# A change to a kernel

A Trainium2 kernel in Tile. Each change is traced through the code before it is run; then its result is given, and at the end why.

## The inputs

From the reference program:

~~~python
D_MODEL = 1024
BATCH = 1
SEQ = 1024
DEPTH = 2
N_MIXERS = 2
N_META = 16
POOL_WINDOWS = (2, 4, 8, 16)
N_POOL_GROUPS = len(POOL_WINDOWS)
POOL_GC = D_MODEL // N_POOL_GROUPS
HEAD_DIM = 64
N_HEADS = D_MODEL // (2 * HEAD_DIM)
V_DIM = 2 * HEAD_DIM
Q_BLOCK = 128
N_BUCKETS = 32
MAX_DISTANCE = 128
D_FF = ((8 * D_MODEL + 3 * 256 - 1) // (3 * 256)) * 256
N_POOL_LAYERS = (DEPTH + 1) // 2
N_ATTN_LAYERS = DEPTH // 2
RMS_EPS = 1e-6
NEG_INF = -1e30
kernel_name = "hybrid_pool_diffattn_swiglu"
_drawn_inputs = setup_inputs
def setup_inputs(seed: int = 0) -> dict:
    key = jax.random.key(seed)
    ks = jax.random.split(key, 20)
    f32 = jnp.float32
    nrm = lambda k, s, sc: jax.random.normal(k, s, f32) * sc
    D, F = D_MODEL, D_FF
    return {
        "x": nrm(ks[0], (BATCH, SEQ, D), 1.0),
        "meta_tokens": nrm(ks[1], (N_META, D), 1.0),
        "rel_bias": nrm(ks[2], (N_BUCKETS, N_HEADS), 0.5),
        "mix_norm_g": 1.0 + nrm(ks[3], (DEPTH, D), 0.05),
        "ffn_norm_g": 1.0 + nrm(ks[4], (DEPTH, D), 0.05),
        "pool_w": nrm(ks[5], (N_POOL_LAYERS, N_POOL_GROUPS, POOL_GC, POOL_GC), POOL_GC ** -0.5),
        "pool_scale": 1.0 + nrm(ks[6], (N_POOL_LAYERS, D), 0.1),
        "attn_w_qkv": nrm(ks[7], (N_ATTN_LAYERS, D, 3 * D), D ** -0.5),
        "attn_w_o": nrm(ks[8], (N_ATTN_LAYERS, D, D), D ** -0.5),
        "lambda_q1": nrm(ks[9], (N_ATTN_LAYERS, HEAD_DIM), 0.1),
        "lambda_k1": nrm(ks[10], (N_ATTN_LAYERS, HEAD_DIM), 0.1),
        "lambda_q2": nrm(ks[11], (N_ATTN_LAYERS, HEAD_DIM), 0.1),
        "lambda_k2": nrm(ks[12], (N_ATTN_LAYERS, HEAD_DIM), 0.1),
        "subln_g": 1.0 + nrm(ks[13], (N_ATTN_LAYERS, V_DIM), 0.05),
        "ffn_w_gate": nrm(ks[14], (DEPTH, D, F), D ** -0.5),
        "ffn_w_up": nrm(ks[15], (DEPTH, D, F), D ** -0.5),
        "ffn_w_down": nrm(ks[16], (DEPTH, F, D), F ** -0.5),
        "final_norm_g": 1.0 + nrm(ks[17], (D,), 0.05),
    }
def setup_inputs(seed=0):
    import zlib
    import numpy as np
    out = dict(_drawn_inputs(seed))
    spreads = {}
    factors = {}
    for name, (base, spread) in spreads.items():
        noise = np.random.default_rng([zlib.crc32(name.encode()), seed]).standard_normal(out[name].shape)
        drawn = base * np.exp(spread * noise) if base else spread * noise
        out[name] = __import__('jax').numpy.asarray(drawn.astype(out[name].dtype))
    for name, factor in factors.items():
        out[name] = (out[name] * factor).astype(out[name].dtype)
    return out
~~~

## The kernel

This version passes the check below. Parts that the changes do not touch are left out, as marked.

~~~python
import math
from contextlib import ExitStack
import numpy as np
import concourse.bass as bass
import concourse.tile as tile
from concourse import mybir
F32 = mybir.dt.float32
F32R = mybir.dt.float32r
AF = mybir.ActivationFunctionType
ALU = mybir.AluOpType
AX = mybir.AxisListType
P = 128
D = 1024
KT = D // P
N_META = 16
SEQ = 1024
L = SEQ + N_META
F = 2816
FT = F // P
NH = 8
HD = 64
WC = (348, 348, 344)
C0 = (0, 348, 696)
NCH = 3
WMAX = 348
HALO = 16
KB = 116
NKB = 9
NBUCK = 32
MAXDIST = 128
EPS = 1e-6
NEG = -1e30
LAMBDA_INIT = 0.8 - 0.6 * math.exp(-0.3 * 1)
BW = 240
NU = BW + P - 1
# ... lines 36 to 41 stand in the diff
        nc = self.nc
        self.const = ctx.enter_context(tc.tile_pool(name="const", bufs=1))
        self.xnp = ctx.enter_context(tc.tile_pool(name="xnp", bufs=6))
        self.wp = ctx.enter_context(tc.tile_pool(name="wp", bufs=4))
        self.psA = ctx.enter_context(tc.tile_pool(name="psA", bufs=2, space=bass.MemoryType.PSUM))
        self.psB = ctx.enter_context(tc.tile_pool(name="psB", bufs=4, space=bass.MemoryType.PSUM))
        c = self.const
        self.ident = c.tile([P, P], F32, name="ident")
        self.ones = c.tile([P, P], F32, name="ones")
        self.vec = c.tile([P, 49], F32, name="vec")
        self.eps = c.tile([P, 1], F32, name="eps")
        self.flip = c.tile([P, P], F32, name="flip")
# ... lines 54 to 59 stand in the diff
    def psb(self, nm):
# ... lines 61 to 67 stand in the diff
        nc.sync.dma_start(raw, src)
# ... lines 69 to 75 stand in the diff
        wh, wl = w
        xh, xl = x
# ... lines 78 to 124 stand in the diff
    def open_ffn_pools(self, ctx):
        tc = self.tc
        self.hp = ctx.enter_context(tc.tile_pool(name="hp", bufs=1, reuse_waits="tile"))
        self.dp = ctx.enter_context(tc.tile_pool(name="dp", bufs=4, reuse_waits="tile"))
        self.fp = ctx.enter_context(tc.tile_pool(name="fp", bufs=7, reuse_waits="tile"))
        self.tp = ctx.enter_context(tc.tile_pool(name="tp", bufs=2, reuse_waits="tile"))
    def mix_gen(self, c, mx, pw, r):
        nc = self.nc
        w = WC[c]
        h = self.hs[c]
        hr = self.xnp.tile([P, KT, WMAX + HALO], F32, tag="xx", name=f"hr_{c}")
# ... lines 136 to 140 left out
        src = {}
        def window(g):
            win = 2 << g
            eng = nc.gpsimd if g == 3 else nc.vector
# ... lines 145 to 166 left out
        for g in range(4):
# ... lines 168 to 175 left out
            for kk in range(2):
                k = 2 * g + kk
                t = x[:, kk, HALO : HALO + w]
                ph = self.fp.tile([P, WMAX], F32R, tag="ah", name=f"ph_{c}_{k}")
                pl = self.fp.tile([P, WMAX], F32R, tag="al", name=f"pl_{c}_{k}")
                nc.scalar.copy(ph[:, :w], t)
                eng = nc.gpsimd if kk and g < 3 else nc.vector
                eng.tensor_tensor(pl[:, :w], t, ph[:, :w].bitcast(F32), op=ALU.subtract)
                pp.append((ph[:, :w], pl[:, :w]))
            yield
            wv = [t.rearrange("p (g k n) -> p g k n", g=2, k=2) for t in pw[g // 2]]
            for mm in range(2):
                m = 2 * g + mm
                ps = self.psb(f"pm_{c}_{m}")
                for kk in range(2):
                    ww = [t[:, g % 2, kk, mm * P : mm * P + P] for t in wv]
# ... lines 192 to 198 stand in the diff
        def phase_a(f, c, g, u):
            a, b = rng[c]
            w = b - a
            xh, xl = xn[c]
            ps = self.psa(f"gu_{l}_{f}_{c}")
            for s, wt in ((0, g), (1, u)):
                for k in range(KT):
                    ww = [t[:, k * P : k * P + P] for t in wt]
# ... lines 207 to 215 stand in the diff
            nc.scalar.copy(ah[:, :w], at[:, :w])
            nc.vector.tensor_tensor(al[:, :w], at[:, :w], ah[:, :w].bitcast(F32), op=ALU.subtract)
            acts[f, c] = (ah[:, :w], al[:, :w])
        def phase_b(j, fs, c):
            a, b = rng[c]
            w = b - a
            h = self.hs[c]
            for m in range(KT):
                ps = self.psb(f"y_{l}_{j}_{c}_{m}")
                for i, f in enumerate(fs):
                    ww = [t[:, m * P : m * P + P] for t in down[f]]
                    self.mm3(ps[:, :w], ww, acts[f, c], i == 0, i == len(fs) - 1)
                nc.vector.tensor_tensor(h[:, m, a:b], h[:, m, a:b], ps[:, :w], op=ALU.add)
                yield
        def load_gu(f, eng=None):
            return (
                self.load_w(ap["gate"][l * FT + f], self.wp, f"g{l}_{f}", "w", eng),
                self.load_w(ap["up"][l * FT + f], self.wp, f"u{l}_{f}", "w", eng),
# ... lines 234 to 279 stand in the diff
        self.vdram = tc.dram_tile((NH, NU + 1), F32, name="vdram")
        self.lam = c.tile([P, 1], F32, name="lam")
        self.subg = c.tile([P, 1], F32, name="subg")
        with tc.tile_pool(name="su", bufs=1) as su:
            rb = su.tile([NBUCK + 1, NH], F32, name="rb")
            oh = su.tile([NBUCK + 1, NU + 1], F32, name="oh")
# ... lines 286 to 288 left out
            ps = self.psb("ps_bias")
            nc.tensor.matmul(ps[:NH, : NU + 1], rb, oh, start=True, stop=True)
            vs = su.tile([NH, NU + 1], F32, name="vs")
            nc.vector.tensor_copy(vs, ps[:NH, : NU + 1])
# ... lines 293 to 296 left out
            pr = su.tile([P, 2, HD], F32, name="pr")
# ... lines 298 to 303 left out
            nc.vector.scalar_tensor_tensor(self.lam, ex[:, 0:1], LAMBDA_INIT, ex[:, 1:2], op0=ALU.add, op1=ALU.subtract)
            nc.vector.tensor_scalar(self.subg, self.gcol("subg", 0), 1.0 - LAMBDA_INIT, None, op0=ALU.mult)
    def load_bias(self, h):
        raw = self.ap_pool.tile([P, BW], F32, tag="vt", bufs=2, name=f"braw_{h}")
        base = self.vdram[h : h + 1, :BW]
        src = bass.AP(tensor=base.tensor, offset=base.offset, ap=[[1, P], [1, BW]])
        self.nc.sync.dma_start(raw, src)
        ps = self.psb(f"bflip_{h}")
        self.nc.tensor.matmul(ps[:, :BW], self.flip, raw, start=True, stop=True)
        t = self.ap_pool.tile([P, BW], F32, tag="bias", name=f"bias_{h}")
        self.nc.scalar.copy(t, ps[:, :BW])
# ... lines 315 to 331 stand in the diff
        wt = s["w"][wi]
        if c == 1 and wi < 2:
            self.proj_w(h, s, wi + 1)
        a = N_META if (wi == 0 and c == 0) else 0
        b = WC[c]
        xh, xl = xn[c]
        ps = self.psb(f"pj_{h}_{wi}_{c}")
# ... lines 339 to 372 stand in the diff
        w = nk // nseg
        if nseg == 1:
            t = self.psa(f"s_{h}_{i}")
# ... lines 376 to 391 stand in the diff
        ssum = self.sp.tile([P, 2], F32, tag="ssum", name=f"ssum_{h}_{i}")
        E = []
        rs = self.sp.tile([P, 2], F32, tag="rs", name=f"rs_{h}_{i}")
        E = [None, None]
        for m in (1, 0):
            tail = main[m][:, nseg - 1, w - bw : w]
            nc.vector.tensor_tensor(tail, tail, bias, op=ALU.add)
            nm = negm[:, m : m + 1]
            nc.vector.tensor_reduce(nm, main[m], op=ALU.max, axis=AX.XY, negate=True)
            if k0:
                nm2 = self.sp.tile([P, 2], F32, tag="nm2", name=f"nm2_{h}_{m}")
# ... lines 403 to 409 stand in the diff
            if k0:
                s2 = self.sp.tile([P, 1], F32, tag="s2", name=f"s2_{h}_{m}")
                nc.scalar.activation(e[:, :k0], ovf[m], AF.Exp, bias=nm, accum_out=s2)
                nc.vector.tensor_tensor(sm, sm, s2, op=ALU.add)
            nc.vector.reciprocal(rs[:, m : m + 1], sm)
            if m:
                nc.vector.tensor_tensor(rs[:, 1:2], rs[:, 1:2], self.lam, op=ALU.mult)
                nc.gpsimd.tensor_scalar(e[:, :n], e[:, :n], rs[:, 1:2], 1.0, op0=ALU.mult, op1=ALU.mult)
            E[m] = e
        nc.vector.scalar_tensor_tensor(E[0][:, :n], E[0][:, :n], rs[:, 0:1], E[1][:, :n], op0=ALU.mult, op1=ALU.subtract)
        nb = -(-n // KB)
        end = min(nb * KB, L)
        if end > n:
            nc.gpsimd.memset(E[0][:, n:end], 0.0)
        return E[0]
    def flip_a(self, h, i, a):
# ... lines 426 to 433 stand in the diff
            for j, (kb, rows) in enumerate(grp):
                nc.tensor.transpose(pt[:rows, j, :], a[:, kb * KB : kb * KB + rows], self.ident)
            rows = grp[0][1]
            assert all(r == rows for _, r in grp)
            hv = ah[:rows, b0 : b0 + len(grp), :]
            nc.scalar.copy(hv, pt[:rows, : len(grp), :])
            nc.vector.tensor_tensor(al[:rows, b0 : b0 + len(grp), :], pt[:rows, : len(grp), :], hv.bitcast(F32), op=ALU.subtract)
        return ah, al
    def attend(self, h, s, i, aa, o8, ssq):
        nc = self.nc
# ... lines 444 to 462 stand in the diff
        nc.scalar.activation(sq, o8[:, i, :], AF.Square, accum_out=ssq[:, i : i + 1])
    def finish_head(self, h, o8, ssq):
        nc = self.nc
        st = self.sp.tile([P, 8], F32, tag="ost", name=f"ost_{h}")
        nc.scalar.activation(st, ssq, AF.Sqrt, bias=self.eps, scale=1.0 / (2 * HD))
        r8 = self.sp.tile([P, 8], F32, tag="r8", name=f"r8_{h}")
        nc.vector.reciprocal(r8, st)
        nc.gpsimd.tensor_tensor(o8, o8, r8.unsqueeze(2).to_broadcast([P, 8, P]), op=ALU.mult)
        return o8
    def store_head(self, h, o8, ox, rng):
        nc = self.nc
        if ox is None:
            oh = self.ap_pool.tile([P, SEQ], F32R, tag="oh", bufs=1, name=f"oh_{h}")
            ol = self.ap_pool.tile([P, SEQ], F32R, tag="ol", bufs=1, name=f"ol_{h}")
        for j in range(2):
            pt = self.psb(f"ot_{h}_{j}")
            for t in range(4):
                nc.tensor.transpose(pt[:, t * P : t * P + P], o8[:, 4 * j + t, :], self.ident)
            lo, hi = 512 * j, 512 * j + 512
            if ox is None:
                pieces = [(lo, hi, oh[:, lo:hi], ol[:, lo:hi])]
            else:
                pieces = []
                for c in range(NCH):
                    a, b = rng[c]
                    o = C0[c] + a - N_META
                    p0, p1 = max(lo, o), min(hi, o + b - a)
                    if p0 < p1:
                        pieces.append((p0, p1, *[t[:, NH - 1, a + p0 - o : a + p1 - o] for t in ox[c]]))
            for p0, p1, hv, lv in pieces:
                src = pt[:, p0 - lo : p1 - lo]
                nc.scalar.activation(hv, src, AF.Copy, scale=self.subg)
                nc.vector.scalar_tensor_tensor(lv, src, self.subg, hv.bitcast(F32), op0=ALU.mult, op1=ALU.subtract)
        if ox is None:
            nc.sync.dma_start(self.odram[h, 0], oh.bitcast(F32))
            nc.sync.dma_start(self.odram[h, 1], ol.bitcast(F32))
    def load_ox(self, c, rng):
        nc = self.nc
        a, b = rng[c]
        o = C0[c] + a - N_META
        pair = []
        for hl in range(2):
            t = self.xnp.tile([P, KT, WMAX + HALO], F32R, tag="xx", name=f"ox_{c}_{hl}")
            for h0, h1 in ((0, 6), (6, 7)):
# ... lines 507 to 601 stand in the diff
        tail = [(N_META, WC[0]), (0, WC[1]), (0, WC[2])]
        self.hdram = hdram = tc.dram_tile((NCH, P, KT, WMAX), F32, name="hdram")
        with ExitStack() as fctx:
            self.open_ffn_pools(fctx)
            self.hs = self.new_h("0")
            def load_x(c):
                src = ap["x"][:, KT * C0[c] : KT * (C0[c] + WC[c])].rearrange("p (k n) -> p k n", k=KT)
                for k0 in (0, 4):
                    nc.sync.dma_start(self.hs[c][:, k0 : k0 + 4, : WC[c]], src[:, k0 : k0 + 4, :])
            self.cnt = self.const.tile([P, 4, HALO], F32, name="cnt")
# ... lines 612 to 662 stand in the diff
    large = max_exact + (np.log(nf / np.float32(max_exact)) / np.float32(math.log(MAXDIST / max_exact)) * np.float32(NBUCK - max_exact)).astype(np.int32)
    large = np.minimum(large, NBUCK - 1)
    return np.where(n < max_exact, n, large)
def constants():
    onehot = np.zeros((NBUCK + 1, NU + 1), np.float32)
    delta = (NU - 1 - np.arange(NU)) - (P - 1)
    for x, d in enumerate(delta):
# ... lines 670 to 687 left out
def kernel(**inputs):
# ... lines 689 to 694 left out
    xt = np.concatenate([v["meta_tokens"], v["x"][0]], axis=0).T.reshape(KT, P, L).transpose(1, 0, 2)
    xt = np.concatenate([xt[:, :, C0[c] : C0[c] + WC[c]].reshape(P, -1) for c in range(NCH)], axis=1)
# ... lines 697 to 727 left out
~~~

## The check

Each version is built for the chip and then run in the instruction-level simulator with its race detector on. The run must end, and the outputs must be finite and agree with the reference within bounds. A version can fail by a data race, a semaphore race, a deadlock, NaN or inf, wrong values, a read of memory that it has not written, or a refusal by the build. The simulator fills memory that was never written with NaN and refuses most reads of bytes that still belong to an earlier tile. Tile gives a tile its slot at its first write; tiles of one tag take their slots in the order in which the code first writes them, while other ready work may be reordered; a deadlock over slots is found when the kernel is built. The race detector takes semaphore waits and drains, with what follows from them, as order. Queue order serves between TensorE's matmuls and transposes, except in the row-tile case below; on another engine it does not order a compute instruction's write after an earlier compute instruction's read, whatever the distance. It also counts as data races, when nothing orders them, two engines on one PSUM bank and 32-partition quadrant, reads included; two matmuls from different row tiles of one tiling mode into one bank and quadrant; and two Pool instructions in which different Q7 cores both read or both write the same 16 partitions, the cores being counted from each operand's start partition. A wait on an engine's compute instruction covers its earlier compute instructions. Most reads of SBUF or PSUM bytes last written under another tensor's name are refused, padding included.

## Change 1, to the kernel above

~~~diff
--- before.py
+++ after.py
@@ -36,6 +36,18 @@
 VCOLS = {"mix0": 0, "ffn0": 8, "mix1": 16, "ffn1": 24, "fin": 32, "pscale": 40, "subg": 48}
 def kblocks(n):
     return [(b, min(KB, L - b * KB)) for b in range(-(-n // KB))]
+def drain(*gens):
+    gens = list(gens)
+    while gens:
+        for g in list(gens):
+            if next(g, gens) is gens:
+                gens.remove(g)
+def fill(gen, n):
+    for _ in range(n):
+        next(gen, None)
+def seq(*gens):
+    for g in gens:
+        yield from g
 class Trunk:
     def __init__(self, ctx, tc, ap):
         self.ctx, self.tc, self.nc, self.ap = ctx, tc, tc.nc, ap
@@ -54,6 +66,7 @@
         nc.vector.memset(self.ones, 1.0)
         nc.vector.memset(self.eps, EPS)
         self.hs = None
+        self.pre = {0: {"w": {}}}
     def gcol(self, nm, k):
         o = VCOLS[nm] + k
         return self.vec[:, o : o + 1]
@@ -61,7 +74,7 @@
         return self.psB.tile([P, 512], F32, tag="b", name=nm)
     def psa(self, nm):
         return self.psA.tile([P, 2, 512], F32, tag="a", name=nm)
-    def load_w(self, src, pool, nm, tag, eng=None):
+    def load_w(self, src, pool, nm, tag, eng=None, pieces=1):
         nc = self.nc
         eng = eng or nc.vector
         raw = self.wp.tile([P, D], F32, tag="raw", bufs=2, name=f"raw_{nm}")
@@ -69,7 +82,9 @@
         wh = pool.tile([P, D], F32R, tag=f"{tag}h", name=f"{nm}_h")
         wl = pool.tile([P, D], F32R, tag=f"{tag}l", name=f"{nm}_l")
         nc.scalar.copy(wh, raw)
-        eng.tensor_tensor(wl, raw, wh.bitcast(F32), op=ALU.subtract)
+        step = D // pieces
+        for o in range(0, D, step):
+            eng.tensor_tensor(wl[:, o : o + step], raw[:, o : o + step], wh[:, o : o + step].bitcast(F32), op=ALU.subtract)
         return wh, wl
     def mm3(self, out, w, x, first, last):
         nc = self.nc
@@ -78,47 +93,62 @@
         nc.tensor.matmul(out, wh, xh, start=first, stop=False)
         nc.tensor.matmul(out, wh, xl, start=False, stop=False)
         nc.tensor.matmul(out, wl, xh, start=False, stop=last)
-    def rstd(self, h, a, b, nm, npe=2):
+    def rstd_gen(self, out, h, a, b, nm, lag=9):
         nc = self.nc
         w = b - a
-        ps = self.psb(f"ms_{nm}")
-        acc = self.tp.tile([P, WMAX], F32, tag="acc", name=f"acc_{nm}")
-        nacc = KT - npe
+        acc = self.tp.tile([P, WMAX], F32, tag="acc", bufs=3, name=f"acc_{nm}")
         for k in range(KT):
             sq = self.tp.tile([P, WMAX], F32, tag="sq", bufs=3, name=f"sq_{nm}_{k}")
             nc.scalar.activation(sq[:, :w], h[:, k, a:b], AF.Square)
-            if k >= nacc:
-                nc.tensor.matmul(ps[:, :w], self.ones, sq[:, :w], start=k == 0, stop=k == KT - 1)
-            elif k == 0:
+            if k == 0:
                 prev = sq
             else:
                 x = prev if k == 1 else acc
-                nc.gpsimd.tensor_tensor(acc[:, :w], x[:, :w], sq[:, :w], op=ALU.add)
-                if k == nacc - 1:
-                    nc.tensor.matmul(ps[:, :w], self.ones, acc[:, :w], start=True, stop=npe == 0)
-        nc.scalar.activation(acc[:, :w], ps[:, :w], AF.Sqrt, bias=self.eps, scale=1.0 / D)
-        r = self.tp.tile([P, WMAX], F32, tag="rstd", bufs=3, name=f"rstd_{nm}")
-        nc.vector.reciprocal(r[:, :w], acc[:, :w])
-        return r
-    def norm_gen(self, out, h, c, a, b, g, nm, npe=2, npool=3):
+                eng = nc.gpsimd if lag else nc.vector
+                eng.tensor_tensor(acc[:, :w], x[:, :w], sq[:, :w], op=ALU.add)
+        for _ in range(lag):
+            yield
+        ps = self.psb(f"ms_{nm}")
+        blk = [(j, min(KB, w - j)) for j in range(0, w, KB)]
+        ncol = len(blk)
+        rows = min(n for _, n in blk)
+        st = self.tp.tile([P, 2, 4], F32, tag="st", bufs=2, name=f"st_{nm}")
+        for j, (o, n) in enumerate(blk):
+            nc.tensor.matmul(ps[:n, j : j + 1], acc[:, o : o + n], self.ones[:, 0:1], start=True, stop=True)
+        parts = [(0, ncol, KB)] if rows == KB else [(0, ncol - 1, KB), (ncol - 1, ncol, rows)]
+        for c0, c1, n in parts:
+            nc.scalar.activation(st[:n, 0, c0:c1], ps[:n, c0:c1], AF.Sqrt, bias=self.eps[:n], scale=1.0 / D)
+            nc.vector.reciprocal(st[:n, 1, c0:c1], st[:n, 0, c0:c1])
+        yield
+        pr = self.psb(f"mr_{nm}")
+        for j, (o, n) in enumerate(blk):
+            nc.tensor.matmul(pr[:, o : o + n], st[:n, 1, j : j + 1].to_broadcast([n, P]), self.ident[:n, :n], start=True, stop=True)
+        nc.scalar.copy(acc[:, :w], pr[:, :w])
+        out[nm] = acc
+    def rstd(self, h, a, b, nm, lag=0):
+        out = {}
+        drain(self.rstd_gen(out, h, a, b, nm, lag))
+        return out[nm]
+    def norm_gen(self, out, h, c, a, b, g, nm, lag=9, npool=3):
         nc = self.nc
         w = b - a
-        r = self.rstd(h, a, b, nm, npe)
+        o = {}
+        yield from self.rstd_gen(o, h, a, b, nm, lag)
+        r = o[nm]
         yield
         xh = self.xnp.tile([P, KT, WMAX + HALO], F32R, tag="xx", name=f"xh_{nm}")
         xl = self.xnp.tile([P, KT, WMAX + HALO], F32R, tag="xx", name=f"xl_{nm}")
         for k in range(KT):
-            t = self.tp.tile([P, WMAX], F32, tag="sq", bufs=3, name=f"xt_{nm}_{k}")
+            t = self.tp.tile([P, WMAX], F32, tag="xt", bufs=3, name=f"xt_{nm}_{k}")
             nc.vector.scalar_tensor_tensor(t[:, :w], h[:, k, a:b], self.gcol(g, k), r[:, :w], op0=ALU.mult, op1=ALU.mult)
             nc.scalar.copy(xh[:, k, a:b], t[:, :w])
             eng = nc.gpsimd if (k % 2 == 1 and k // 2 < npool) else nc.vector
             eng.tensor_tensor(xl[:, k, a:b], t[:, :w], xh[:, k, a:b].bitcast(F32), op=ALU.subtract)
             yield
         out[c] = (xh, xl)
-    def norm_split(self, h, c, a, b, g, nm, npe=2, npool=3):
+    def norm_split(self, h, c, a, b, g, nm, lag=9, npool=3):
         out = {}
-        for _ in self.norm_gen(out, h, c, a, b, g, nm, npe, npool):
-            pass
+        drain(self.norm_gen(out, h, c, a, b, g, nm, lag, npool))
         return out[c]
     def new_h(self, nm):
         return [self.hp.tile([P, KT, WMAX], F32, tag=f"h{c}", name=f"h{c}_{nm}") for c in range(NCH)]
@@ -192,7 +222,7 @@
                     self.mm3(ps[:, :w], ww, pp[kk], kk == 0, kk == 1)
                 nc.vector.scalar_tensor_tensor(h[:, m, :w], ps[:, :w], self.gcol("pscale", m), h[:, m, :w], op0=ALU.mult, op1=ALU.add)
             yield
-    def ffn(self, l, xn, rng, done, head=None, hook=None, nf=2):
+    def ffn(self, l, xn, rng, done, head=None, hook=None, tailhook=None, nf=2):
         nc, ap = self.nc, self.ap
         chunks = [list(range(i, min(i + nf, FT))) for i in range(0, FT, nf)]
         acts, down = {}, {}
@@ -207,9 +237,9 @@
                     self.mm3(ps[:, s, :w], ww, (xh[:, k, a:b], xl[:, k, a:b]), k == 0, k == KT - 1)
                     if k % 2:
                         yield
-            st = self.tp.tile([P, WMAX], F32, tag="silu", name=f"s_{l}_{f}_{c}")
+            st = self.tp.tile([P, WMAX], F32, tag="silu", bufs=3, name=f"s_{l}_{f}_{c}")
             nc.scalar.activation(st[:, :w], ps[:, 0, :w], AF.Silu)
-            at = self.tp.tile([P, WMAX], F32, tag="act", name=f"a_{l}_{f}_{c}")
+            at = st
             nc.vector.tensor_tensor(at[:, :w], ps[:, 1, :w], st[:, :w], op=ALU.mult)
             ah = self.fp.tile([P, WMAX], F32R, tag="ah", name=f"ah_{l}_{f}_{c}")
             al = self.fp.tile([P, WMAX], F32R, tag="al", name=f"al_{l}_{f}_{c}")
@@ -234,46 +264,37 @@
             )
         def load_d(f, eng=None):
             down[f] = self.load_w(ap["down"][l * FT + f], self.dp, f"d{l}_{f}", "d", eng)
-        def run(*gens):
-            gens = list(gens)
-            while gens:
-                for g in list(gens):
-                    if next(g, self) is self:
-                        gens.remove(g)
-        def seq(*gens):
-            for g in gens:
-                yield from g
         for j, fs in enumerate(chunks):
             first, last = j == 0, j == len(chunks) - 1
             if first or last:
-                eng = nc.gpsimd if first else None
+                eng = None
                 ws = {f: load_gu(f, eng) for f in fs}
                 for f in fs:
                     load_d(f, eng)
             if first:
                 for c in range(NCH):
                     main = seq(*[phase_a(f, c, *ws[f]) for f in fs], phase_b(j, fs, c))
-                    run(main, *([head(c + 1)] if head and c + 1 < NCH else []))
+                    drain(main, *([head(c + 1)] if head and c + 1 < NCH else []))
                 if hook:
                     hook()
             elif last:
-                for c in range(NCH):
-                    run(*[seq(*[phase_a(f, c, *ws[f]) for f in fs])])
-                    if c == 1:
-                        run(phase_b(j, fs, 0))
-                        done(0)
-                        run(phase_b(j, fs, 1))
-                        done(1)
-                run(phase_b(j, fs, NCH - 1))
-                done(NCH - 1)
+                aa = [seq(*[phase_a(f, c, *ws[f]) for f in fs]) for c in range(NCH)]
+                bb = [phase_b(j, fs, c) for c in range(NCH)]
+                drain(seq(aa[0], aa[1], bb[0]))
+                drain(bb[1], done(0))
+                drain(aa[2], done(1))
+                if tailhook:
+                    tailhook()
+                drain(bb[2])
+                drain(done(2))
             else:
                 for f in fs:
                     ws = load_gu(f)
                     load_d(f)
                     for c in range(NCH):
-                        run(phase_a(f, c, *ws))
+                        drain(phase_a(f, c, *ws))
                 for c in range(NCH):
-                    run(phase_b(j, fs, c))
+                    drain(phase_b(j, fs, c))
     def setup_bias(self):
         nc, ap, tc = self.nc, self.ap, self.tc
         c = self.const
@@ -315,17 +336,16 @@
         return t
     def attn_prep(self, h):
         s = self.pre.pop(h, {"w": {}})
-        s["bias"] = self.load_bias(h)
         pl = self.ap_pool
-        s["qh"] = pl.tile([P, L], F32R, tag="qh", name=f"qh_{h}")
-        s["ql"] = pl.tile([P, L], F32R, tag="ql", name=f"ql_{h}")
-        s["kh"] = pl.tile([P, L], F32R, tag="kh", name=f"kh_{h}")
+        for m in range(2):
+            s["qs", m] = pl.tile([P, SEQ], F32R, tag=f"qs{m}", name=f"qs{m}_{h}")
+            s["kd", m] = pl.tile([P, L], F32R, tag=f"kd{m}", name=f"kd{m}_{h}")
         s["kl"] = pl.tile([P, L], F32R, tag="kl", name=f"kl_{h}")
         s["vhl"] = pl.tile([KB, NKB, 2 * P], F32R, tag="vhl", name=f"vhl_{h}")
         return s
     def proj_w(self, h, s, wi):
         if wi not in s["w"]:
-            s["w"][wi] = self.load_w(self.ap["wqkv"][wi * NH + h], self.wp, f"w{wi}_{h}", "w")
+            s["w"][wi] = self.load_w(self.ap["wqkv"][wi * NH + h], self.wp, f"w{wi}_{h}", "w", self.nc.gpsimd if h else None, 4)
     def proj_step(self, h, s, xn, step):
         nc, ap = self.nc, self.ap
         wi, c = divmod(step, NCH)
@@ -339,34 +359,60 @@
         for k in range(KT):
             ww = [t[:, k * P : k * P + P] for t in wt]
             self.mm3(ps[:, : b - a], ww, (xh[:, k, a:b], xl[:, k, a:b]), k == 0, k == KT - 1)
+            if k % 2:
+                yield
         o, w = C0[c] + a, b - a
+        half = [slice(HD * m, HD * m + HD) for m in range(2)]
         if wi == 0:
-            qh, ql = s["qh"][:, o : o + w], s["ql"][:, o : o + w]
-            nc.scalar.activation(qh, ps[:, :w], AF.Copy, scale=HD ** -0.5)
-            nc.vector.scalar_tensor_tensor(ql, ps[:, :w], HD ** -0.5, qh.bitcast(F32), op0=ALU.mult, op1=ALU.subtract)
+            o -= N_META
+            sc = HD ** -0.5
+            for m in range(2):
+                own, oth = half[m], half[1 - m]
+                q = s["qs", m]
+                nc.scalar.activation(q[own, o : o + w], ps[own, :w], AF.Copy, scale=sc)
+                nc.vector.scalar_tensor_tensor(q[oth, o : o + w], ps[own, :w], sc, q[own, o : o + w].bitcast(F32), op0=ALU.mult, op1=ALU.subtract)
         elif wi == 1:
-            kh, kl = s["kh"][:, o : o + w], s["kl"][:, o : o + w]
-            nc.scalar.copy(kh, ps[:, :w])
-            nc.vector.tensor_tensor(kl, ps[:, :w], kh.bitcast(F32), op=ALU.subtract)
+            for m in range(2):
+                own, oth = half[m], half[1 - m]
+                k = s["kd", m]
+                nc.scalar.copy(k[own, o : o + w], ps[own, :w])
+                nc.vector.tensor_tensor(s["kl"][own, o : o + w], ps[own, :w], k[own, o : o + w].bitcast(F32), op=ALU.subtract)
+            if c == NCH - 1:
+                for m in range(2):
+                    own, oth = half[m], half[1 - m]
+                    k = s["kd", m].bitcast(F32)
+                    nc.sync.dma_start(k[oth, :], k[own, :])
         else:
             vt = self.ap_pool.tile([P, WMAX], F32, tag="vt", bufs=2, name=f"vt_{h}_{c}")
             nc.scalar.copy(vt[:, :w], ps[:, :w])
-            pt = self.psb(f"vtr_{h}_{c}").rearrange("p (b n) -> p b n", n=P)
-            bl = kblocks(L)[3 * c : 3 * c + 3]
-            for i, (kb, rows) in enumerate(bl):
-                nc.tensor.transpose(pt[:rows, i, :], vt[:, i * KB : i * KB + rows], self.ident)
-            full = 3 if c < 2 else 2
-            parts = [(0, full, KB)] + ([(2, 3, L - 8 * KB)] if c == 2 else [])
-            for i0, i1, rows in parts:
-                vh = s["vhl"][:rows, 3 * c + i0 : 3 * c + i1, 0:P]
-                vl = s["vhl"][:rows, 3 * c + i0 : 3 * c + i1, P : 2 * P]
-                nc.scalar.copy(vh, pt[:rows, i0:i1, :])
-                nc.vector.tensor_tensor(vl, pt[:rows, i0:i1, :], vh.bitcast(F32), op=ALU.subtract)
+            s["vt", c] = vt
+    def v_split(self, h, s, c):
+        nc = self.nc
+        vt = s.pop(("vt", c))
+        pt = self.psb(f"vtr_{h}_{c}").rearrange("p (b n) -> p b n", n=P)
+        for i, (kb, rows) in enumerate(kblocks(L)[3 * c : 3 * c + 3]):
+            nc.tensor.transpose(pt[:rows, i, :], vt[:, i * KB : i * KB + rows], self.ident)
+        full = 3 if c < 2 else 2
+        parts = [(0, full, KB)] + ([(2, 3, L - 8 * KB)] if c == 2 else [])
+        for i0, i1, rows in parts:
+            vh = s["vhl"][:rows, 3 * c + i0 : 3 * c + i1, 0:P]
+            vl = s["vhl"][:rows, 3 * c + i0 : 3 * c + i1, P : 2 * P]
+            nc.scalar.copy(vh, pt[:rows, i0:i1, :])
+            nc.vector.tensor_tensor(vl, pt[:rows, i0:i1, :], vh.bitcast(F32), op=ALU.subtract)
+    def proj_gen(self, h, s, xn, order):
+        for wi, c in order:
+            drain(self.proj_step(h, s, xn, wi * NCH + c))
+            yield
+        while True:
+            yield
+    def v_pending(self, h, s):
+        for c in range(NCH):
+            if ("vt", c) in s:
+                self.v_split(h, s, c)
     def scores(self, h, s, i):
         nc = self.nc
         pl = self.ap_pool
         n = N_META + P * (i + 1)
-        q0 = N_META + P * i
         nk = n if i < 7 else n - N_META
         k0 = n - nk
         nseg = 1 if nk <= 512 else 2
@@ -376,16 +422,23 @@
             main = [t[:, m : m + 1, :w] for m in range(2)]
         else:
             main = [self.psa(f"s{m}_{h}_{i}")[:, :, :w] for m in range(2)]
-        ovf = [self.psb(f"so{m}_{h}")[:, :N_META] for m in range(2)] if k0 else None
-        def score(outs, ka, kb):
-            for pi, (qq, kk) in enumerate((("qh", "kh"), ("qh", "kl"), ("ql", "kh"))):
-                for m in range(2):
-                    r = slice(HD * m, HD * m + HD)
-                    nc.tensor.matmul(outs[m], s[qq][r, q0 : q0 + P], s[kk][r, ka:kb], start=pi == 0, stop=pi == 2)
+        if k0:
+            ovf = [self.psb(f"so{m}_{h}")[:, :N_META] for m in range(2)]
+        qsl = slice(P * i, P * i + P)
+        def score(out, m, ka, kb, low):
+            r = slice(HD * m, HD * m + HD)
+            if low:
+                nc.tensor.matmul(out, s["qs", m][r, qsl], s["kl"][r, ka:kb], start=False, stop=True)
+            else:
+                nc.tensor.matmul(out, s["qs", m][:, qsl], s["kd", m][:, ka:kb], start=True, stop=False)
         for g in range(nseg):
-            score([main[m][:, g, :] for m in range(2)], k0 + g * w, k0 + (g + 1) * w)
+            for low in (False, True):
+                for m in (1, 0):
+                    score(main[m][:, g, :], m, k0 + g * w, k0 + (g + 1) * w, low)
         if k0:
-            score(ovf, 0, N_META)
+            for m in (1, 0):
+                for low in (False, True):
+                    score(ovf[m], m, 0, N_META, low)
         bw = min(BW, n)
         bias = s["bias"][:, BW - bw :]
         negm = self.sp.tile([P, 2], F32, tag="negm", name=f"negm_{h}_{i}")
@@ -403,7 +456,7 @@
                 nc.vector.tensor_reduce(nm2[:, 0:1], ovf[m], op=ALU.max, axis=AX.X, negate=True)
                 nc.vector.tensor_tensor(nm2[:, 1:2], nm2[:, 0:1], nm, op=ALU.min)
                 nm = nm2[:, 1:2]
-            e = pl.tile([P, NKB * KB], F32, tag=f"e{m}", name=f"e{m}_{h}_{i}")
+            e = pl.tile([P, NKB * KB], F32, tag=f"e{m}", bufs=2 - m, name=f"e{m}_{h}_{i}")
             ev = e[:, k0:n].rearrange("p (g w) -> p g w", g=nseg)
             sm = ssum[:, m : m + 1]
             nc.scalar.activation(ev, main[m], AF.Exp, bias=nm, accum_out=sm)
@@ -426,8 +479,8 @@
         nc = self.nc
         n = N_META + P * (i + 1)
         bl = kblocks(n)
-        ah = self.ap_pool.tile([KB, NKB, P], F32R, tag="ath", name=f"ath_{h}_{i}")
-        al = self.ap_pool.tile([KB, NKB, P], F32R, tag="atl", name=f"atl_{h}_{i}")
+        ah = self.ap_pool.tile([KB, NKB, P], F32R, tag="ath", bufs=1, name=f"ath_{h}_{i}")
+        al = self.ap_pool.tile([KB, NKB, P], F32R, tag="atl", bufs=1, name=f"atl_{h}_{i}")
         for b0 in range(0, len(bl), 4):
             grp = bl[b0 : b0 + 4]
             pt = self.psb(f"at_{h}_{i}_{b0}").rearrange("p (b n) -> p b n", n=P)
@@ -444,19 +497,15 @@
         ah, al = aa
         bl = kblocks(N_META + P * (i + 1))
         po = self.psb(f"o_{h}_{i}")
-        for j, (kb, rows) in enumerate(bl):
-            v = s["vhl"][:rows, kb, :]
-            last = j == len(bl) - 1
-            def full(stop):
-                nc.tensor.matmul(po[:, : 2 * P], ah[:rows, kb, :], v, start=j == 0, stop=stop)
-            def part():
-                nc.tensor.matmul(po[:, :P], al[:rows, kb, :], v[:, :P], start=False, stop=False)
-            if last:
-                part()
-                full(True)
-            else:
-                full(False)
-                part()
+        nl = len(bl) - 1
+        def full(j):
+            kb, rows = bl[j]
+            nc.tensor.matmul(po[:, : 2 * P], ah[:rows, kb, :], s["vhl"][:rows, kb, :], start=j == 0, stop=j == nl)
+        for j in range(nl):
+            full(j)
+        for kb, rows in bl:
+            nc.tensor.matmul(po[:, :P], al[:rows, kb, :], s["vhl"][:rows, kb, :P], start=False, stop=False)
+        full(nl)
         nc.scalar.copy(o8[:, i, :], po[:, P : 2 * P])
         nc.vector.tensor_tensor(o8[:, i, :], po[:, :P], o8[:, i, :], op=ALU.add)
         sq = self.sp.tile([P, P], F32, tag="osq", bufs=1, name=f"osq_{h}_{i}")
@@ -507,95 +556,126 @@
                 nc.sync.dma_start(t[:, h0:h1, a:b].bitcast(F32), self.odram[h0:h1, hl, :, o : o + b - a].rearrange("h p n -> p h n"))
             pair.append(t)
         return pair
-    def wo_early(self, m, ox, rng):
+    def wo_early_gen(self, oxs, rng):
         nc = self.nc
         a, b = rng[0]
         w = b - a
-        wt = self.load_w(self.ap["wo"][m], self.wp, f"woe_{m}", "w", nc.gpsimd)
-        hx = self.ap_pool.tile([P, WMAX], F32, tag="hx", name=f"hx_{m}")
-        nc.sync.dma_start(hx[:, :w], self.hdram[0, :, m, a:b])
-        ps = self.psb(f"woe_{m}")
-        for k in range(NH - 1):
-            ww = [t[:, k * P : k * P + P] for t in wt]
-            self.mm3(ps[:, :w], ww, [t[:, k, a:b] for t in ox], k == 0, k == NH - 2)
-        nc.vector.tensor_tensor(hx[:, :w], hx[:, :w], ps[:, :w], op=ALU.add)
-        nc.sync.dma_start(self.hdram[0, :, m, a:b], hx[:, :w])
+        for m in range(KT):
+            wt = self.load_w(self.ap["wo"][m], self.wp, f"woe_{m}", "w", nc.gpsimd if m % 2 else nc.vector)
+            hx = self.ap_pool.tile([P, WMAX], F32, tag="hx", name=f"hx_{m}")
+            nc.sync.dma_start(hx[:, :w], self.hdram[0, :, m, a:b])
+            ps = self.psb(f"woe_{m}")
+            ox = oxs[0]
+            for k in range(NH - 1):
+                ww = [t[:, k * P : k * P + P] for t in wt]
+                self.mm3(ps[:, :w], ww, [t[:, k, a:b] for t in ox], k == 0, k == NH - 2)
+                if k in (1, 3):
+                    yield
+            nc.vector.tensor_tensor(hx[:, :w], hx[:, :w], ps[:, :w], op=ALU.add)
+            nc.sync.dma_start(self.hdram[0, :, m, a:b], hx[:, :w])
+            yield
     def attention(self, xn, rng):
         tc = self.tc
         self.odram = tc.dram_tile((NH, 2, P, SEQ), F32, name="odram")
         with tc.tile_pool(name="att", bufs=2, reuse_waits="tile") as apool, tc.tile_pool(name="att_s", bufs=4, reuse_waits="tile") as sp:
             self.ap_pool, self.sp = apool, sp
-            self.pre = {}
             cur = self.attn_prep(0)
-            for wi in range(3):
-                self.proj_w(0, cur, wi)
-            for c in range(NCH):
-                for wi in range(3):
-                    self.proj_step(0, cur, xn, wi * NCH + c)
+            pj = self.proj_gen(0, cur, xn, [(wi, c) for c in range(NCH) for wi in range(3)])
+            for n in range(3 * NCH + 1):
+                next(pj)
+                if n % 3 == 0:
+                    self.v_pending(0, cur)
+            cur["bias"] = self.load_bias(0)
             a = self.scores(0, cur, 0)
-            pend = None
-            ox = None
+            prev = None
+            ox = []
             for h in range(NH):
-                nxt = self.attn_prep(h + 1) if h + 1 < NH else None
-                if h == 0:
-                    self.proj_w(1, nxt, 0)
+                nxt = None
+                if h + 1 < NH:
+                    nxt = self.attn_prep(h + 1)
+                    if h == 0:
+                        self.proj_w(1, nxt, 0)
+                    filler = self.proj_gen(h + 1, nxt, xn, [(wi, c) for wi in range(3) for c in range(NCH)])
+                    plan = [1, 1, 1, 1, 1, 1, 1, 2]
+                else:
+                    filler = self.wo_early_gen(ox, rng)
+                    plan = [0, 0, 0, 4, 4, 4, 4, 4]
                 o8 = apool.tile([P, 8, P], F32, tag="o8", name=f"o8_{h}")
                 ssq = sp.tile([P, 8], F32, tag="ssq", name=f"ssq_{h}")
                 for i in range(8):
+                    n = plan[i]
                     if i < 7:
                         an = self.scores(h, cur, i + 1)
                     elif nxt is not None:
                         an = self.scores(h + 1, nxt, 0)
+                    if i == 0:
+                        self.v_pending(h, cur)
+                    elif nxt is not None:
+                        self.v_pending(h + 1, nxt)
+                    fill(filler, n)
+                    if prev is not None:
+                        self.attend(*prev)
+                        if prev[2] == 7:
+                            self.finish_head(prev[0], *prev[4:])
                     aa = self.flip_a(h, i, a)
-                    if i == 6 and h + 2 < NH:
+                    if i == 1 and h:
+                        self.store_head(h - 1, prev_o8, None, rng)
+                    if i == 2 and nxt is None:
+                        ox.append(self.load_ox(0, rng))
+                    if i == 4 and nxt is not None:
+                        nxt["bias"] = self.load_bias(h + 1)
+                    if i == 5 and h + 2 < NH:
                         self.pre[h + 2] = {"w": {}}
                         self.proj_w(h + 2, self.pre[h + 2], 0)
-                    if nxt is not None:
-                        self.proj_step(h + 1, nxt, xn, i)
-                        if i == 7:
-                            self.proj_step(h + 1, nxt, xn, 8)
-                    elif i >= 2:
-                        if i == 2:
-                            ox = [self.load_ox(c, rng) for c in range(NCH)]
-                        self.wo_early(i - 2, ox[0], rng)
-                    self.attend(h, cur, i, aa, o8, ssq)
+                    prev = (h, cur, i, aa, o8, ssq)
                     a = an
-                    if i == 1 and pend is not None:
-                        self.store_head(*pend, None, rng)
-                self.finish_head(h, o8, ssq)
-                pend = (h, o8)
+                prev_o8 = o8
                 cur = nxt
-            for m in (6, 7):
-                self.wo_early(m, ox[0], rng)
-            self.store_head(*pend, ox, rng)
+            fill(filler, 2)
+            self.attend(*prev)
+            self.finish_head(prev[0], *prev[4:])
+            fill(filler, 99)
+            for c in range(1, NCH):
+                ox.append(self.load_ox(c, rng))
+            self.store_head(NH - 1, prev_o8, ox, rng)
         return ox
-    def wo_tail(self, ox, rng):
-        nc, ap = self.nc, self.ap
-        wr = self.load_w(ap["wo7"], self.wp, "wo7", "w")
+    def wo_gen(self, c, ms, ox, rng, ws):
+        nc = self.nc
+        a, b = rng[c]
+        w = b - a
+        h = self.hs[c]
+        for m in ms:
+            if m not in ws:
+                pool, tag = (self.wp, "w") if m < 4 else (self.dp, "d")
+                ws[m] = self.load_w(self.ap["wo"][m], pool, f"wo_{m}", tag)
+            ps = self.psb(f"wo_{c}_{m}")
+            for k in range(KT):
+                ww = [t[:, k * P : k * P + P] for t in ws[m]]
+                self.mm3(ps[:, :w], ww, [t[:, k, a:b] for t in ox[c]], k == 0, k == KT - 1)
+                if k % 4 == 3:
+                    yield
+            nc.vector.tensor_tensor(h[:, m, a:b], h[:, m, a:b], ps[:, :w], op=ALU.add)
+    def wo_last(self, ox, rng):
+        nc = self.nc
+        wr = self.load_w(self.ap["wo7"], self.dp, "wo7", "d")
         a, b = rng[0]
         w = b - a
+        h = self.hs[0]
+        yield
         for m in range(KT):
             ps = self.psb(f"wot_{m}")
             self.mm3(ps[:, :w], [t[:, m * P : m * P + P] for t in wr], [t[:, NH - 1, a:b] for t in ox[0]], True, True)
-            h = self.hs[0]
             nc.vector.tensor_tensor(h[:, m, a:b], h[:, m, a:b], ps[:, :w], op=ALU.add)
-        xn = [self.norm_split(self.hs[0], 0, a, b, "ffn1", "f10")]
-        ws = []
-        for m in range(KT):
-            pool, tag = (self.wp, "w") if m < 4 else (self.dp, "d")
-            ws.append(self.load_w(ap["wo"][m], pool, f"wo_{m}", tag))
-        for c in range(1, NCH):
-            a, b = rng[c]
-            w = b - a
-            h = self.hs[c]
-            for m in range(KT):
-                ps = self.psb(f"wo_{c}_{m}")
-                for k in range(KT):
-                    ww = [t[:, k * P : k * P + P] for t in ws[m]]
-                    self.mm3(ps[:, :w], ww, [t[:, k, a:b] for t in ox[c]], k == 0, k == KT - 1)
-                nc.vector.tensor_tensor(h[:, m, a:b], h[:, m, a:b], ps[:, :w], op=ALU.add)
-            xn.append(self.norm_split(h, c, a, b, "ffn1", f"f1{c}"))
-        return xn
+            if m % 2:
+                yield
+    def wo_tail(self, ox, rng):
+        xn, ws = {}, {}
+        def norm(c):
+            return self.norm_gen(xn, self.hs[c], c, *rng[c], "ffn1", f"f1{c}")
+        drain(self.wo_gen(1, range(0, 3), ox, rng, ws))
+        drain(self.wo_gen(1, range(3, 8), ox, rng, ws), seq(self.wo_last(ox, rng), norm(0)))
+        drain(self.wo_gen(2, range(0, 8), ox, rng, ws), norm(1))
+        return xn, norm(2)
     def run(self):
         nc, tc, ap = self.nc, self.tc, self.ap
         full = [(0, w) for w in WC]
@@ -612,51 +692,62 @@
             warm = self.const.tile([P, 1], F32, name="warm")
             nc.scalar.activation(warm, self.eps, AF.Sqrt)
             load_x(0)
+            nc.sync.dma_start(self.ident, ap["ident"])
             nc.sync.dma_start(self.vec, ap["vecs"])
             nc.sync.dma_start(self.cnt, ap["cnt"])
             pw = [self.load_w(ap["pw"][j], self.dp, f"pw{j}", "d") for j in range(2)]
             load_x(1)
             load_x(2)
-            nc.sync.dma_start(self.ident, ap["ident"])
             nc.sync.dma_start(self.flip, ap["flip"])
             xn0, xn1 = {}, {}
             mctx = ExitStack()
             mx = mctx.enter_context(tc.tile_pool(name="mx", bufs=2, reuse_waits="tile"))
-            rs = {0: self.rstd(self.hs[0], 0, WC[0], "m00", KT)}
+            rs = {0: self.rstd(self.hs[0], 0, WC[0], "m00")}
             def head(c):
                 w = WC[c]
                 yield from self.mix_gen(c, mx, pw, rs[c])
-                yield from self.norm_gen(xn0, self.hs[c], c, 0, w, "ffn0", f"f0{c}", KT)
+                yield from self.norm_gen(xn0, self.hs[c], c, 0, w, "ffn0", f"f0{c}", 0 if c == 0 else 3)
             def hook():
                 mctx.close()
                 self.setup_bias()
             def done(c):
-                xn1[c] = self.norm_split(self.hs[c], c, 0, WC[c], "mix1", f"m1{c}")
+                yield from self.norm_gen(xn1, self.hs[c], c, 0, WC[c], "mix1", f"m1{c}")
                 nc.sync.dma_start(hdram[c, :, :, : WC[c]], self.hs[c][:, :, : WC[c]])
             for n, _ in enumerate(head(0)):
                 if n in (3, 6):
                     c = n // 3
-                    rs[c] = self.rstd(self.hs[c], 0, WC[c], f"m0{c}", KT)
-            self.ffn(0, xn0, full, done, head, hook)
-        xn = [xn1[c] for c in range(NCH)]
-        ox = self.attention(xn, tail)
+                    rs[c] = self.rstd(self.hs[c], 0, WC[c], f"m0{c}", 1)
+            def tailhook():
+                for wi in range(3):
+                    self.proj_w(0, self.pre[0], wi)
+            self.ffn(0, xn0, full, done, head, hook, tailhook)
+        ox = self.attention(xn1, tail)
         with ExitStack() as fctx:
             self.open_ffn_pools(fctx)
             self.hs = self.new_h("1")
-            for c in range(NCH):
+            for c in (1, 0, 2):
                 nc.sync.dma_start(self.hs[c][:, :, : WC[c]], hdram[c, :, :, : WC[c]])
-            xn1 = self.wo_tail(ox, tail)
+            xn1, side = self.wo_tail(ox, tail)
             def final(c):
                 a, b = tail[c]
                 w = b - a
                 h = self.hs[c]
-                r = self.rstd(h, a, b, f"fin{c}", KT if c == NCH - 1 else 2)
+                ro = {}
+                yield from self.rstd_gen(ro, h, a, b, f"fin{c}", 0 if c == NCH - 1 else 9)
+                r = ro[f"fin{c}"]
+                yield
                 o = C0[c] + a - N_META
                 for k in range(KT):
-                    nc.vector.scalar_tensor_tensor(h[:, k, a:b], h[:, k, a:b], self.gcol("fin", k), r[:, :w], op0=ALU.mult, op1=ALU.mult)
+                    hk = h[:, k, a:b]
+                    if k in (1, 4):
+                        nc.scalar.activation(hk, hk, AF.Copy, scale=self.gcol("fin", k))
+                        nc.gpsimd.tensor_tensor(hk, hk, r[:, :w], op=ALU.mult)
+                    else:
+                        nc.vector.scalar_tensor_tensor(hk, hk, self.gcol("fin", k), r[:, :w], op0=ALU.mult, op1=ALU.mult)
+                    yield
                     if k % 2:
                         nc.sync.dma_start(ap["out"].rearrange("(k p) n -> p k n", p=P)[:, k - 1 : k + 1, o : o + w], h[:, k - 1 : k + 1, a:b])
-            self.ffn(1, xn1, tail, final)
+            self.ffn(1, xn1, tail, final, lambda c: side if c == 1 else iter(()))
 def t5_bucket(n):
     max_exact = NBUCK // 2
     nf = np.maximum(n, max_exact).astype(np.float32)
~~~

### Trace

1. Hunks in order:
   - Module helpers `drain`, `fill`, `seq`. `self.pre` moves to `__init__`. `load_w` gains `pieces`.
   - `rstd_gen`: tag "acc" bufs 3, new "st", PSUM "b" tiles `ms_` and `mr_`. `norm_gen` uses tag "xt".
   - `ffn`: "silu" bufs 3, "act" dropped, new last-chunk order, `tailhook`.
   - `attn_prep` and `proj_step`: `qs0/qs1` [128,1024], `kd0/kd1` [128,1040], an SBUF-to-SBUF DMA, deferred `v_split`.
   - `scores`: 128-row matmul plus 64-row matmul; e1 bufs 1. `flip_a`: ath/atl bufs 1. `attend`: reordered matmuls.
   - `wo_early_gen`, the attention loop, `wo_gen`, `wo_last`, `wo_tail`, `final`, DMA order.

2. `rstd_gen` for w=348 has blocks (0,116), (116,116), (232,116). For 344 the last block is 112, and for the tail of chunk 0 (16 to 348, w=332) it is 100, giving parts (0,2,116) and (2,3,100). Each `matmul(ps[:n, j : j + 1], acc[:, o : o + n], self.ones[:, 0:1], start=True, stop=True)` fills rows 0..n-1 of column j. Does a later `start=True` harm earlier columns of that bank? The Trainium skill's PSUM page says that flag clears bits, not data, and nothing accumulates here. Sqrt and reciprocal read exactly `[:n, c0:c1]`. The second matmul computes the sum over p of st[p]·ident[p,col], which is st[col] on all 128 rows. Columns 0..w-1 are all written before the copy back to `acc`. `ident` is now loaded before the first `rstd`. The values are right.

3. Tag "acc" has three slots and now holds the result as well. Can it lock? rs[0] is first; rs[1] and rs[2] come at n=3 and n=6. `mix_gen` yields at least eight times, so both precede f00. f00's `acc` needs a slot, and rs[0]'s readers in `mix_gen(0)` all come earlier in the code. f01 then takes f00's slot or rs[1]'s, f02 likewise. No first write waits on a later reader. "sq" and "xt" have three slots each and no yield falls while a needed one is held. Space in tp: 12 tiles of 1392 bytes before (2+3+3+2+2), 12 after (3+3+3+3), plus two 32-byte `st` tiles: small growth.

4. `at = st` makes the multiply in place, PSUM times SBUF into that SBUF tile with the same indexing, which is legal. The last chunk drains aa[0], aa[1], bb[0], then bb[1] with done(0). done(0) reads hs[0] after bb[0], and its two "xx" tiles replace xn0[0], last read in aa[0]. done(1) runs beside aa[2], with bb[1] already drained. `tailhook` takes three of four "w" slots held by gate/up of two f; aa[2], their last reader, is drained before it. acts needs 6 of 7 "ah" slots.

5. Projection of q: chunk 0 has a=16, o=16-16=0, w=332; chunk 1 o=332; chunk 2 o=680, w=344, ending at 1024. So `qsl = P*i..` matches the former q0 less N_META. `nc.vector.scalar_tensor_tensor(q[oth...], ps[own...], sc, q[own...])` writes the other half. Both inputs start in the same quadrant, with one in PSUM, so the two-SBUF-input hang condition is not met; the skill's held-instruction model compares output quadrant separately, so a differing output start is contemplated. For k, `if c == NCH - 1` issues `dma_start(k[oth, :], k[own, :])` after all three chunks wrote columns 0..1039. In head 0 the order is c-major, yet wi=1, c=2 is still the last k step. Both sides are F32 through a bitcast of one tensor, so the name is unchanged and there is no cast.

6. Scores: the 128-row product gives qh·kh + ql·kh, as qs has qh in its own half and ql in the other, and kd has kh in both. The second adds qh·kl over 64 rows. Does this put different row tiles of one mode into one bank? For nseg=1, main[m] is half m of a [P,2,512] tile, one 2 KiB bank each. For nseg=2 each m has its own tile and each g its own bank. The ovf tiles are separate. Each bank gets one full-array matmul and one 64-row matmul: two modes, never rows 0-63 and rows 64-127 together. The TensorE page states that MATMULs start and complete in program order, so the add follows the start. The check's rule names one tiling mode only; this closes, though it is the access nearest that rule.

7. V tiles: "vt" has two slots. Head 0: vt0 at n=2, split at n=3; vt1 n=5, split n=6; vt2 n=8, split at n=9, the spare yield. Later heads: fills 1×7 then 2, so step 6 (vt0) is at i=6 and is split at i=7 before the fill; steps 7, 8 make vt1, vt2, split at i=0 of the next head. `attend(h,0)` comes at i=1, after all of vhl. `load_bias` shares the tag, at i=4, when no vt is live. Scores(h+1,0) at i=7 need q and k from steps 0..5 and the bias from i=4: all issued.

8. Single-slot tags: attend(i-1) precedes flip_a(i), so ath/atl bufs 1 holds. e1's last reader is inside `scores`. e0(i+1) is written while e0(i) waits for flip_a(i), two slots; e0(i+2) comes after that flip. o8(h) is first written at i=1, and o8(h-2) was stored in the previous head at i=1. store_head(h-1) at i=1 follows finish_head at i=0. Attention space: q/k tiles go from 33280 to 41344 bytes, e from 16704 to 12528, ath/atl from 18432 to 9216: it shrinks.

9. Head 7: `ox` is appended at i=2, and the first `next` of `wo_early_gen` is at i=3. It has 24 yields: 20, 2, then 99 drain it. It holds one "b" bank across yields; scores(7) takes two more, leaving one of four. load_ox needs "xx" slots of xn, whose last readers ran in head 6. odram head 6 is stored at i=1.

10. `wo_tail`: "d" holds four, while wo7 and wo_4..7 make five. Does that lock? wo7 is loaded in `wo_last`'s first step. Its m=6,7 matmuls come when wo_gen is at m=5, before wo_7 is first written. So its slot is free by then. norm(0) replaces ox[0] after wo_last; norm(1) follows the whole of wo_gen(1), and norm(2) follows wo_gen(2). `side` is drained with chunk 0 of ffn(1), before chunk 2 is read.

11. `final`: the ACT copy with a [P,1] scale, then a Pool product of two SBUF tensors from partition 0, both legal. All pairs k-1, k are stored after both products, and the tracked dependencies order the DMA.

12. No step left a fault standing. The riskiest new access is the 64-row accumulation onto a 128-row result, closed by separate banks per m and in-order MATMULs. Remaining doubt is the detector's view of that pair, and the omitted mixer lines. The forecast is a pass.

Verdict before the run: it passes the check (chance of passing: 83 in 100).

### Result

The version passed the check.

## Why change 1 passed

A near version failed with a data race:

~~~text
PsumBankConflict: PSUM bank conflict (core 0): PE WRITE(so_0_8150) and the earlier PE WRITE(so_0_8150) both use PSUM bank 7, partitions 0-31, and nothing orders them: the earlier instruction is PE instruction #5443 and engine PE is only synchronized with PE instructions through #5414. PSUM collision: two Tensor Engine matmuls from different row tiles (stationary operands at SBUF partitions 64 and 0, tiling mode 64x128) write the same PSUM bank quadrant (partitions 0-127 and 0-127) without ordering. The PE array runs different row tiles of one tiling mode concurrently; on trn2 this is NRT error 1004 (PSUM_COLLISION) at 4 or more fp32 columns per matmul and silently wrong sums at 1-2 columns.
[cut]
~~~

From that version to this one:

~~~diff
--- before.py
+++ after.py
@@ -424,6 +424,5 @@
             main = [self.psa(f"s{m}_{h}_{i}")[:, :, :w] for m in range(2)]
         if k0:
-            so = self.psb(f"so_{h}")
-            ovf = [so[:, 32 * m : 32 * m + N_META] for m in range(2)]
+            ovf = [self.psb(f"so{m}_{h}")[:, :N_META] for m in range(2)]
         qsl = slice(P * i, P * i + P)
         def score(out, m, ka, kb, low):
@@ -610,8 +609,8 @@
                     elif nxt is not None:
                         an = self.scores(h + 1, nxt, 0)
-                    if nxt is not None:
+                    if i == 0:
+                        self.v_pending(h, cur)
+                    elif nxt is not None:
                         self.v_pending(h + 1, nxt)
-                    elif i == 0:
-                        self.v_pending(h, cur)
                     fill(filler, n)
                     if prev is not None:
~~~

The easiest place to break is the new score scheme. Its second matmul contracts 64 rows only, `s["qs", m][r, qsl]` with `r` starting at partition 0 for m=0 and 64 for m=1. Those are two row tiles of one tiling mode.

By the PSUM page, by the check's rule and by the message, two such writes may not share a bank and quadrant unless a wait or an explicit drain orders them. TensorE queue order does not serve there, and disjoint columns do not help.

The line that keeps it right is `ovf = [self.psb(f"so{m}_{h}")[:, :N_META] for m in range(2)]`: each m gets its own [P, 512] fp32 tile, one 2 KiB bank. A bank then sees one full-array matmul and one 64-row matmul. `main` is safe likewise: half m of a `[P, 2, 512]` tile, or a whole tile per m with one bank per g.

The near version put both m into one tile, `so[:, 32 * m : 32 * m + N_META]`. The message names `so_0_8150`, bank 7, stationary operands at partitions 64 and 0, mode 64x128. That fits the `low` matmul of m=1 followed by that of m=0, with only m=0's full-array matmul between them. They write columns 32 to 47 and 0 to 15. The kernel before the change already gave each m its own tile. The second hunk mends another fault, which the message does not report: in heads 1 to 6 the near version never called `v_pending(h, cur)`, so the v tiles of chunks 1 and 2 were not split into `vhl`. The message and the PSUM page agree on harm on trn2 for two row tiles of one tiling mode; the chip case here, with a full-array matmul between the two, is not run.

The trace in hindsight. The forecast was right. Step 6 decided it: it put the row-tile question to `main` and `ovf` and closed it by separate banks, which is the line the near version lacked.

Step 9 has a false count: "holds one "b" bank across yields; scores(7) takes two more, leaving one of four". The `ovf` tiles are taken at i=6 of head 7, before that trip's fill. By then i=3, 4 and 5 have made 12 steps at three yields per m, so m=0 to 3 are complete and no bank is held: two of four remain.

The pass settles in the simulator step 12's doubt about a full-array and a 64-row matmul in one bank. Step 3's count of at least eight yields stands on printed lines: two `yield`s in each of the four trips over g.

To carry over. When a change splits a contraction into matmuls of one tiling mode whose stationary operands start at partitions 0 and 64, check that no PSUM bank and quadrant receives both without a wait or an explicit drain, even at disjoint columns or with a full-array matmul between them.
